# A change to a kernel

A Trainium2 kernel in raw Bass. Each change is traced through the code before it is run; then its result is given, and at the end why.

## The inputs

From the reference program:

~~~python
D_MODEL = 1024
BATCH = 1
SEQ = 512
DEPTH = 2
N_EVEN = (DEPTH + 1) // 2
N_ODD = DEPTH // 2
A_HEADS = 8
HEAD_DIM = 64
A_WIDTH = A_HEADS * HEAD_DIM
ATTN_BLOCK = 128
B_WIDTH = D_MODEL // 2
B_BLOCKS = 8
B_BLOCK_DIM = B_WIDTH // B_BLOCKS
CONV_WIDTH = 4
RG_C = 8.0
IN_AB = 3 * A_WIDTH + A_HEADS + 2 * B_WIDTH
C_WIDTH = 2 * D_MODEL
C_GROUPS = 8
C_GROUP_DIM = C_WIDTH // C_GROUPS
C_CHUNK = 128
MEM_LEN = 256
X_HEADS = 4
X_HEAD_DIM = D_MODEL // X_HEADS
N_GROUPS = 4
EXPERTS_PER_GROUP = 8
N_EXPERTS = N_GROUPS * EXPERTS_PER_GROUP
TOP_K = 2
D_EXPERT = D_MODEL // 2
EPS = 1e-6
kernel_name = "hybrid_fox_rglru_gmlp_hmoe"
~~~

The reference program's inputs, by name, type and shape:

~~~text
x: float32 [1, 512, 1024]
mem: float32 [1, 256, 1024]
norm_mix: float32 [2, 1024]
norm_cross: float32 [2, 1024]
norm_mem: float32 [2, 1024]
norm_ffn: float32 [2, 1024]
ab_w_in: float32 [1, 1024, 2568]
ab_f_bias: float32 [1, 8]
ab_q_gain: float32 [1, 64]
ab_k_gain: float32 [1, 64]
ab_conv_w: float32 [1, 4, 512]
ab_conv_b: float32 [1, 512]
ab_wa: float32 [1, 8, 64, 64]
ab_ba: float32 [1, 512]
ab_wx: float32 [1, 8, 64, 64]
ab_bx: float32 [1, 512]
ab_lambda: float32 [1, 512]
ab_w_out: float32 [1, 1024, 1024]
c_w_in: float32 [1, 1024, 4096]
c_b_in: float32 [1, 4096]
c_v_gain: float32 [1, 2048]
c_w_s: float32 [1, 8, 128, 128]
c_b_s: float32 [1, 8, 128]
c_w_out: float32 [1, 2048, 1024]
x_wq: float32 [2, 1024, 1024]
x_wkv: float32 [2, 1024, 2048]
x_wo: float32 [2, 1024, 1024]
x_q_gain: float32 [2, 256]
x_k_gain: float32 [2, 256]
moe_wg: float32 [2, 1024, 4]
moe_bg: float32 [2, 4]
moe_we: float32 [2, 1024, 32]
moe_be: float32 [2, 32]
moe_w_gate: float32 [2, 32, 1024, 512]
moe_w_up: float32 [2, 32, 1024, 512]
moe_w_down: float32 [2, 32, 512, 1024]
~~~

## The kernel

This version passes the check below. Parts that the changes do not touch are left out, as marked.

~~~python
from contextlib import ExitStack
import concourse.bass as bass
from concourse import mybir
F32 = mybir.dt.float32
F32R = mybir.dt.float32r
U32 = mybir.dt.uint32
I32 = mybir.dt.int32
ACT = mybir.ActivationFunctionType
ALU = mybir.AluOpType
AX = mybir.AxisListType
P = 128
D = 1024
KD = D // P
T = 512
TM = T // P
# ... lines 16 to 23 left out
X_HEADS, X_DIM = 4, 256
A_W = A_HEADS * A_DIM
B_W = 512
CONV = 4
RG_C = 8.0
C_W = 2048
C_GROUPS, C_DIM = 8, 256
GROUPS, PER_GROUP = 4, 8
EXPERTS = GROUPS * PER_GROUP
FE = 512
KF = FE // P
SLOTS = 64
CAP = 56
PASSES = -(-T // CAP)
BIG = 1e30
PAIRS = EXPERTS // 2
BATCHES = PAIRS // 2
STAGES = 6
OVER = 26
GATE, UP, TURN, Y, GATHER, MIX, SEL = 0, 1, 2, 3, 5, 6, 5
FIRST_BANKS = (GATHER, Y, MIX + 1, TURN)
LAST_MIX = ((6, 7, 5, 1), (2, 4, 3, 0))
# ... lines 46 to 53 stand in the diff
THIN = (KD - 1) * 2 * ROUTES + ROUTES + P
STEPS = 4
def dense_plan():
    plan, unit = {}, 0
    for layer in range(LAYERS):
        dense = ([("in", 10), ("out", 4)] if layer % 2 == 0 else [("cin", 16), ("cout", 8)])
        for name, units in dense + [("kv", 6), ("xq", 4), ("kv3", 2), ("xo", 4)]:
            plan[name, layer] = (unit, units)
            unit += units
        plan["moe", layer] = (unit, EXPERTS * 6)
        unit += EXPERTS * 6
    return plan
PLAN = dense_plan()
def filled(b):
    return SLOTS if b < 2 else CAP
# ... lines 69 to 83 stand in the diff
    return where, nth, prev
SLOT, NTH_LOAD, USED_BY = ring_plan()
STEP0 = {}
_steps = 0
for _key, (_u, _n) in PLAN.items():
    if _key[0] != "moe":
        STEP0[_key] = _steps
        _steps += STEPS * _n
def steps_of(name):
    return 16 if name == "cout" else 8
def first_step(name, layer, c):
    return STEP0["kv3", layer] if (name, c) == ("kv", 3) else STEP0[name, layer] + steps_of(name) * c
def round_plan():
    names, half = [], {}
    for l in range(LAYERS):
        names += [("nmix", l, m) for m in range(TM)]
        if l % 2 == 0:
            fox = [(("f", l, 0), 0), (("in", l, 0), 1), (("in", l, 1), 0), (("in", l, 2), 1), (("cT", l, 0), 0),
                   (("qT", l, 0), 0), (("kT", l, 0), 0), (("in", l, 3), 1)]
            fox += [(("top", l, r), 0) for r in range(4)] + [(("in", l, 4), 0)]
# ... lines 104 to 123 left out
        names += [("route", l, 0), ("logits", l, 0), ("rank", l, 0), ("total", l, 0)]
        half["route", l, 0] = 0
    nth, used = {}, [0, 0]
    last = 1
    for name in names:
        half.setdefault(name, 1 - last)
        last = half[name]
        nth[name] = used[last]
        used[last] += 1
    return {name: i for i, name in enumerate(names)}, half, nth
# ... lines 134 to 137 left out
PLAIN = {}
for _name in ROUND:
    if _name[0] not in DENSE and _name[0] != "mix":
        PLAIN[_name] = len(PLAIN)
# ... lines 142 to 146 left out
for _name, _parts, _shape in (("fbias", A_HEADS, (1,)), ("qg", A_DIM, (1,)), ("kg", A_DIM, (1,)),
# ... lines 148 to 150 left out
                              ("rbias", P, (LAYERS, GROUPS + EXPERTS))):
# ... lines 152 to 156 left out
def program(nc, A, out):
    ctx = ExitStack()
    with ctx:
# ... lines 160 to 166 left out
        def sb(name, shape, dt=F32, over=None, skip=0):
            if over is None:
                off = at[0]
                at[0] += -(-width(shape) // 32) * 32
            else:
                off = spot[over][0] + skip
                assert skip + width(shape) <= spot[over][1], (name, over)
            spot[name] = (off, width(shape))
            return nc.alloc_sbuf_tensor_at(name, shape, dt, offset=off)
        def sem(name):
            return ctx.enter_context(nc.semaphore(name))
        x = sb("x", [P, TM, D])
        ring = sb("ring", [P, RING, UNIT])
# ... lines 180 to 182 left out
        slot6 = sb("slot6", [P, UNIT], over="split_buf")
        acts = sb("acts", [P, 8192])
        ah = sb("ah", [P, KD, T], F32R, over="acts")
        al = sb("al", [P, KD, T], F32R, over="acts", skip=16384)
        nat = sb("nat", [P, 2, D])
        slot7 = sb("slot7", [P, UNIT], over="nat")
        gain = sb("gain", [P, 2, D])
        slot8 = sb("slot8", [P, UNIT], over="gain")
        ident = sb("ident", [P, P])
        before = sb("before", [P, P], F32R)
# ... lines 193 to 197 left out
        ids = sb("ids", [P, EXPERTS])
        fold = sb("fold", [2 * ROUTES, ROUTES])
        halfp = sb("halfp", [P, 32])
        onecol = sb("onecol", [P, 1])
        ss = sb("ss", [P, 32])
        rstd = sb("rstd", [P, 32])
        norms = sb("norms", [P, 4, 3, TM])
        mean, vnorm, rnorm, epsn = (norms[:, j, :, :] for j in range(4))
        gcols = sb("gcols", [P, 3 * LAYERS * KD])
        rx = sb("rx", [P, TM])
        xms = sb("xms", [P, 2, TM])
        xrs = sb("xrs", [P, TM])
        grow = sb("grow", [P, LAYERS, KD])
        nmax = sb("nmax", [P, 32])
        rsum = sb("rsum", [P, 32])
        rinv = sb("rinv", [P, 32])
        work = sb("work", [P, 2048])
        slot9 = sb("slot9", [P, UNIT], over="work")
        extra = sb("extra", [P, 16384])
        small = sb("small", [P, PACKED])
        assert at[0] <= nc.sbuf_usable_end, (at[0], nc.sbuf_usable_end)
# ... lines 219 to 224 stand in the diff
            if len(shape) == 2:
                v = v.rearrange("p (a b) -> p a b", b=shape[1])
            return v
        fbias = sm("fbias")
        convw, convb, bab, bxb, lam = sm("convw"), sm("convb"), sm("bab"), sm("bxb"), sm("lam")
        xqg, xkg, gcol, ub, vg, rbias = sm("xqg"), sm("xkg"), sm("gcol"), sm("ub"), sm("vg"), sm("rbias")
        qkg = sb("qkg", [P, 2])
# ... lines 232 to 238 stand in the diff
        rrow = sb("rrow", [P, T], over="thin_w")
        assert at[0] <= nc.sbuf_usable_end, (at[0], nc.sbuf_usable_end)
        E = 1024
        qT = sb("qT", [P, A_PAIRS, T], over="extra", skip=0)
        kT = sb("kT", [P, A_PAIRS, T], over="extra", skip=8 * E)
        qTr = sb("qTr", [P, A_PAIRS, T], F32R, over="extra", skip=16 * E)
        kTr = sb("kTr", [P, A_PAIRS, T], F32R, over="extra", skip=24 * E)
        v0 = sb("v0", [P, TM, A_W], over="extra", skip=32 * E)
        xbT = sb("xbT", [P, 4, T], over="extra", skip=40 * E)
        gbT = sb("gbT", [P, 4, T], over="extra", skip=48 * E)
        kn = sb("kn", [P, TM, A_W], over="extra", skip=56 * E)
        pt0 = sb("pt0", [P, PT_COLS], over="acts", skip=8 * E)
        pt1 = sb("pt1", [P, PT_COLS], over="acts", skip=24 * E)
        pt2 = sb("pt2", [P, PT_COLS], over="nat")
        pt3 = sb("pt3", [P, PT_COLS], over="extra", skip=56 * E)
        negcr = sb("negcr", [P, T], F32R, over="nat", skip=5 * E)
        negm = sb("negm", [P, T], F32R, over="extra", skip=61 * E)
        ov = sb("ov", [P, 2, T], over="work", skip=4096)
        osum = sb("osum", [P, T], over="work")
# ... lines 258 to 263 left out
        negc = sb("negc", [A_HEADS, T], over="work")
        zf = sb("zf", [A_HEADS, T], over="work", skip=2048)
        ef = sb("ef", [A_HEADS, T], over="work", skip=4096)
        assert at[0] <= nc.sbuf_usable_end, (at[0], nc.sbuf_usable_end)
        v1 = sb("v1", [P, TM, C_W], over="extra", skip=0)
        uT = sb("uT", [P, 16, T], over="extra", skip=32 * E)
        gh = sb("gh", [P, 16, T], F32R, over="acts")
        gl = sb("gl", [P, 16, T], F32R, over="extra", skip=32 * E)
        vbias = sb("vbias", [P, 2048], over="nat")
        wsT = sb("wsT", [P, C_GROUPS, P], over="wblk")
        wsn = sb("wsn", [P, C_GROUPS, P], over="acts", skip=28 * E)
        bs = sb("bs", [P, C_GROUPS, P], over="work", skip=4096)
        gt = sb("gt", [P, 2, T], over="work")
        vjunk = sb("vjunk", [P, T], over="extra", skip=36 * E)
        mem = sb("mem", [P, MM, D], over="nat")
        mem_junk = sb("mem_junk", [P, D], over="wblk")
        mh = sb("mh", [P, KD, MEM], F32R, over="extra", skip=0)
        ml = sb("ml", [P, KD, MEM], F32R, over="extra", skip=8 * E)
        xkn = sb("xkn", [P, MM, D], over="extra", skip=24 * E)
        xkT = sb("xkT", [P, KD, MEM], over="extra", skip=32 * E)
        xv = sb("xv", [P, MM, D], over="extra", skip=40 * E)
# ... lines 285 to 310 stand in the diff
        te = sb("te", [P, 2, TM, 2], over="extra", skip=11 * E + 128)
        tew = sb("tew", [P, 2, TM, 4], F32R, over="extra", skip=11 * E + 192)
        xg = sb("xg", [P, 2, KD, 4 * SLOTS], over="extra", skip=12 * E)
        yh = sb("yh", [P, D], F32R, over="acts", skip=0)
        yl = sb("yl", [P, D], F32R, over="acts", skip=4 * E)
        selT = sb("selT", [P, 2, T], F32R, over="acts", skip=8 * E)
        oh = sb("oh", [P, 2, TM, 4 * SLOTS], F32R, over="acts", skip=12 * E)
        sg = sb("sg", [P, FE], over="acts", skip=20 * E)
        hh = sb("hh", [P, FE], over="acts", skip=22 * E)
        hT = sb("hT", [P, KF, 2 * SLOTS], over="acts", skip=24 * E)
        tabw = sb("tabw", [P, EXPERTS, TM, 4], F32R, over="extra", skip=28 * E)
# ... lines 322 to 332 stand in the diff
        stage_used = sem("stage_used")
        consts_ready = sem("consts_ready")
        params = sem("params_loaded")
        x_loaded = [sem(f"x_loaded{m}") for m in range(TM)]
        squares = sem("squares")
        norm_rstd = sem("norm_rstd")
        var_ready, rstd_ready = sem("var_ready"), sem("rstd_ready")
        hi_ready = sem("hi_ready")
        sq_ready, sq_used = sem("sq_ready"), sem("sq_used")
        heads_ready = sem("heads_ready")
        res_added = sem("res_added")
        out_stored = sem("out_stored")
        S = {n: sem(n) for n in (
            "small_loaded0 small_loaded1 small_loaded2 small_hi small_lo "
            "f_z f_e f_ln negc_ready v_ready xb_ready sp_e sp_ln xc_ready rg_sig rg_l rg_exp rg_var "
            "rg_sqrt rec_ready rec_hi rec_lo gate_ready "
            "rows_clear c_rows fs_done fe_done fo_done fo_copied fo_ready fo_hi fo_lo q_turned q_out s_done mx_done p_done pn_done pt_done pt_copied o_done o_hi o_copied "
            "gains_loaded gains_loaded2 gains_turned gains_ready f_scaled k_rounded k_copied gb_scaled u_scaled u_out blocks_loaded mem_loaded spatial_done v_pre v_out vbias_loaded bs_loaded v_scaled ws_loaded ws_masked ws_turned wsT_ready gt_ready gt_hi gt_lo "
            "g_sub g_exp e_sub e_exp cnt_ready tab_ready "
            "small_scaled x_half xt_turned xt_hi xt_lo half_squares x_rstd xn_hi xn_lo xn_low tabw_ready lg_copied oh_tile oh_ready x_gathered xg_ready sel_done selT_ready slot_w wcol_ready silu_done "
            "h_ready hT_done hT_ready yh_ready y_split mixed y_added half_down half_mixed half_out"
        ).split()}
        over_full = [sem(f"over_full{l}") for l in range(LAYERS)]
        over_step = [sem(f"over_step{l}") for l in range(LAYERS)]
        chain, achain, pchain = sem("dve_chain"), sem("act_chain"), sem("pool_chain")
        settled = sem("settled")
# ... lines 359 to 371 left out
                      "out": (A["ab_w_out"][0], 512 * c),
                      "cin": (A["c_w_in"][0], 512 * ((c + 4) % 8)),
                      "kv": (A["x_wkv"][l], 512 * c),
                      "kv3": (A["x_wkv"][l], 512 * 3),
                      "xq": (A["x_wq"][l], 512 * c),
                      "xo": (A["x_wo"][l], 512 * c)}[name]
            k0 = 4 * ((u + 1) % 2) if name == "out" else 4 * (u % 2)
            return kcols(w, col, 512)[:, k0:k0 + 4], 512
        def row_bcast(v, n):
            return v.rearrange("(a n) -> a n", a=1).to_broadcast([P, n])
        def expert_unit(l, q, j):
            stage, p = divmod(j, 2)
            if stage < 4:
                w = A["moe_w_gate" if stage < 2 else "moe_w_up"]
                src = w[l][bass.ds(q * 2 + p, 1)].rearrange("a (p k) f -> p (a k) f", p=P)
                return src[:, 4 * (stage % 2):4 * (stage % 2) + 4], 512
            src = A["moe_w_down"][l][bass.ds(q * 2 + p, 1)].rearrange("a (p k) f -> p (a k) f", p=P)
            return src[:, 2 * (stage - 4):2 * (stage - 4) + 2], 1024
        def units_before(unit):
            dense = sum(min(max(unit - u, 0), n) for (name, _), (u, n) in PLAN.items() if name != "moe")
# ... lines 392 to 398 stand in the diff
        def by_row(v):
            return v.rearrange("p (c k) -> p k c", k=KD)
        def half_by_row(v, c):
            return by_row(v)[:, :, 64 * c:64 * (c + 1)]
        def half_row(v, c):
            return v.rearrange("p (k c) -> p k c", k=KD)[:, :, 64 * c:64 * (c + 1)]
        def after(eng, s, n):
            if not isinstance(n, int) or n > 0:
                eng.wait_ge(s, n)
        def nats_upto(kind, l):
            done = NORMS[:NORMS.index((kind, l)) + 1]
            return sum(MM if k == "mem" else TM for k, _ in done)
        def settle(eng):
            eng.sem_inc(settled, 1)
        def first_bank(name):
            return 4 * HALF[name] + (TURN_BANK[name[:2]][name[2]] if name[:2] in TURN_BANK else 0)
        def round_done(eng, name):
            if name[0] in DENSE:
                eng.wait_ge(w_used, first_step(*name) + steps_of(name[0]))
            else:
                eng.wait_ge(acc_done, PLAIN[name] + 1)
# ... lines 420 to 438 left out
        def split_hi(act, pos, upto):
            for t in range(pos, upto):
                unit, s = unit_of_step(t)
# ... lines 442 to 444 left out
                if s == 0:
                    act.wait_ge(ring_full[SLOT[unit]], 16 * NTH_LOAD[unit])
                after(act, w_used, t - STAGE + 1)
                act.activation(wh[:, t % STAGE, :], ring[:, SLOT[unit], 512 * s:512 * (s + 1)],
                               ACT.Copy, **({} if g is None else dict(scale=g))).then_inc(wh_ready, 1)
            return max(pos, upto)
        def split_lo(dve, pos, upto):
            for t in range(pos, upto):
                unit, s = unit_of_step(t)
                dve.wait_ge(wh_ready, t + 1)
                g = gain_of_step(t)
                if g is None:
                    dve.tensor_tensor(wl[:, t % STAGE, :], ring[:, SLOT[unit], 512 * s:512 * (s + 1)],
                                      wh[:, t % STAGE, :].bitcast(F32), ALU.subtract).then_inc(wl_ready, 1)
                else:
                    dve.scalar_tensor_tensor(out=wl[:, t % STAGE, :], in0=ring[:, SLOT[unit], 512 * s:512 * (s + 1)], scalar=g,
# ... lines 461 to 469 left out
        items_x = [(h, i) for h in range(X_HEADS) for i in range(TM)]
        N_ITEMS = len(items_x)
# ... lines 472 to 477 left out
        def fox_scores(u):
            return 4 + 2 * (u % 2)
        def fox_out(g):
            return 2 * (g % 2)
        @block.sync
        def _(sp):
            def free_slot(unit, l):
                user = USED_BY[unit]
                if user is not None:
                    dense, moe = units_before(user + 1)
                    if dense > units_before(user)[0]:
                        sp.wait_ge(wl_ready, STEPS * dense)
                    else:
                        sp.wait_ge(stage_used, (moe + 1) // 2)
                elif SLOT[unit] == RING:
                    sp.wait_ge(w_used, STEPS * units_before(unit)[0])
                elif SLOT[unit] == RING + 1:
                    sp.wait_ge(acc_done, PLAIN["nmem", l, MM - 1] + 1)
                    sp.wait_ge(squares, nats_upto("mem", l))
# ... lines 497 to 506 stand in the diff
                sp.dma_start(slot(u, cols), src).then_inc(ring_full[SLOT[u]], 16)
            sp.dma_start(x[:, 0, :], x_in[:, 0, :]).then_inc(x_loaded[0], 16)
            load_dense("in", 0, 0)
            for m in range(1, TM):
                sp.dma_start(x[:, m, :], x_in[:, m, :]).then_inc(x_loaded[m], 16)
            for (name, l), (u0, n) in PLAN.items():
                if name != "moe":
                    for u in range(u0 + (1 if name in ("in", "cin") else 0), u0 + n):
                        load_dense(name, l, u)
                    continue
                for q in range(PAIRS):
                    for j in range(2 * STAGES):
                        u = u0 + 2 * STAGES * q + j
                        free_slot(u, l)
                        src, cols = expert_unit(l, q, j)
                        sp.dma_start(slot(u, cols), src).then_inc(ring_full[SLOT[u]], 16)
                if l + 1 < LAYERS:
                    load_dense("cin", l + 1, PLAN["cin", l + 1][0])
                sp.wait_ge(S["tab_ready"], l + 1)
                n = sp.value_load(mosti[0:1, 0:1], min_val=0, max_val=T)
                with sp.If(n > CAP):
                    with sp.Fori(1, PASSES) as c:
                        with sp.If(n > c * CAP):
                            sp.wait_ge(stage_used, STAGES * PAIRS * (l + 1))
                            with sp.Fori(0, PAIRS) as e:
                                for part, k in enumerate((0, 10, 12)):
                                    sp.wait_ge(over_step[l], c * (OVER * PAIRS) + e * OVER + (1 - OVER * PAIRS + k))
                                    for j in range(4):
                                        src, cols = expert_unit(l, e, 4 * part + j)
                                        sp.dma_start(slot(u0 + OVER_AT[j], cols), src).then_inc(over_full[l], 16)
                            sp.wait_ge(over_step[l], c * (OVER * PAIRS) + 1)
                            settle(sp)
                        sp.nop()
                sp.nop()
            for m in range(TM):
                sp.wait_ge(S["half_out"], TM * (LAYERS - 1) + m + 1)
                sp.dma_start(x_out[:, m, 0:512], x[:, m, 0:512]).then_inc(out_stored, 16)
            sp.wait_ge(out_stored, 2 * 16 * TM)
        @block.tensor
        def _(pe):
# ... lines 547 to 588 left out
            def norm_T(kind, l, tiles):
                for m in tiles:
# ... lines 591 to 607 left out
                    mm.then_inc(acc_done, 1)
# ... lines 609 to 621 left out
            def thin_f(l):
                b = begin(("f", l, 0))
                pe.wait_ge(S["small_lo"], 1)
# ... lines 625 to 631 left out
                norm_row(l, b + 1).then_inc(acc_done, 1)
# ... lines 633 to 643 left out
            def first_turns(l):
                begin(("route", l, 0))
                for m in range(TM):
                    x_turn(l, 0, m)
            def routing(l):
# ... lines 649 to 656 left out
                pe.wait_ge(S["small_lo"], l + 2)
# ... lines 658 to 666 left out
                products(1, 1, (2, 4)).then_inc(acc_done, 1)
                b = begin(("logits", l, 0))
                for m in range(TM):
                    if m < TM - 1:
                        pe.wait_ge(S["lg_copied"], (TM - 1) * l + m + 1)
                    else:
                        wait_taken(pe, ("route", l, 0))
                    mm = pe.matmul(ps[:, b, m * P:m * P + ROUTES], lgT[:, m * P:(m + 1) * P], fold[:, :], start=True, stop=True)
                mm.then_inc(acc_done, 1)
# ... lines 676 to 678 left out
                flat = cnt[:, :, :].rearrange("p m e -> p (m e)")
                mm = pe.matmul(ps[:, b, 0:TM * EXPERTS], before[:, :], flat, start=True, stop=False)
                for m in range(1, TM):
                    mm = pe.matmul(ps[:, b, m * EXPERTS:TM * EXPERTS], ones[:, :], flat[:, 0:(TM - m) * EXPERTS],
                                   start=False, stop=(m == TM - 1))
                mm.then_inc(acc_done, 1)
                b = begin(("total", l, 0))
                for m in range(TM):
                    mm = pe.matmul(ps[:, b, 0:EXPERTS], ones[:, :], cnt[:, m, :], start=(m == 0), stop=(m == TM - 1))
                mm.then_inc(acc_done, 1)
                idle_products(first_bank(("rank", l, 0)) + 2, 5)
            def fox(l):
                def c_turn():
# ... lines 692 to 696 left out
                    mm.then_inc(acc_done, 1)
                def heads_turn(name, src, n):
# ... lines 699 to 703 left out
                    mm.then_inc(acc_done, 1)
                def row_of(h):
                    return identr[:, h:h + 1].to_broadcast([P, P])
                def tops(r):
                    def run():
# ... lines 709 to 724 left out
                        mm.then_inc(acc_done, 1)
                    return run
                def m_turn():
# ... lines 728 to 732 left out
                    mm.then_inc(acc_done, 1)
# ... lines 734 to 769 left out
                for g in range(2):
# ... lines 771 to 773 left out
                    mm.then_inc(acc_done, 1)
# ... lines 775 to 788 left out
            def gmlp(l):
                pe.wait_ge(S["y_added"], TM * PAIRS * l)
                def row():
                    b = begin(("rrow", l, 0))
                    norm_row(l, b).then_inc(acc_done, 1)
# ... lines 794 to 821 left out
            def cross(l):
# ... lines 823 to 827 left out
                def k_turn(r):
                    def run():
# ... lines 830 to 835 left out
                        mm.then_inc(acc_done, 1)
# ... lines 837 to 839 left out
                t0, h0, q0 = N_ITEMS * l, X_HEADS * l, KD * l
# ... lines 841 to 857 left out
                def transposes(n):
# ... lines 859 to 864 left out
                    mm.then_inc(S["pt_done"], 1)
                def values(h):
# ... lines 867 to 874 left out
                    mm.then_inc(S["o_done"], 1)
# ... lines 876 to 886 left out
                for n in range(N_ITEMS):
                    if n + SCORES < N_ITEMS:
                        scores(n + SCORES)
                    if n + 1 < N_ITEMS:
# ... lines 891 to 897 left out
                def first():
                    pe.wait_ge(S["p_done"], t0 + N_ITEMS)
                    heads_out(0)()
                def last_values():
                    values(X_HEADS - 1)
                    heads_out(1)()
                dense("xo", l, 0, ah, al, between={0: first, 1: lambda: transposes(N_ITEMS - 1), 2: last_values, 4: heads_out(2),
# ... lines 905 to 960 left out
            def experts(l):
                u0 = PLAN["moe", l][0]
# ... lines 963 to 965 left out
                def unit(q, stage, p):
                    return u0 + 2 * STAGES * q + 2 * stage + p
                def loaded(q, stage):
                    for p in range(2):
                        u = unit(q, stage, p)
                        pe.wait_ge(ring_full[SLOT[u]], 16 * NTH_LOAD[u])
                    return lambda p: slot(unit(q, stage, p), 512 if stage < 4 else 1024)
# ... lines 973 to 1011 left out
                def do_slots(q):
# ... lines 1013 to 1015 left out
                    elif q == 0:
# ... lines 1017 to 1032 left out
                def do_hidden(q, bank, part):
# ... lines 1034 to 1037 left out
                    elif part == 0:
# ... lines 1039 to 1110 left out
                pe.wait_ge(S["tab_ready"], l + 1)
                n = pe.value_load(mosti[0:1, 0:1], min_val=0, max_val=T)
                pair(PAIRS - 1)
                with pe.If(n > CAP):
                    pe.wait_ge(S["y_added"], TM * PAIRS * (l + 1))
                    with pe.Fori(1, PASSES) as c:
                        with pe.If(n > c * CAP):
                            with pe.Fori(0, PAIRS) as e:
# ... lines 1119 to 1134 left out
                                hidden_in(GATE, 0, 0, 0, lambda p: slot(u0 + OVER_AT[p], 512))
                                hidden_in(GATE, 0, 0, 1, lambda p: slot(u0 + OVER_AT[2 + p], 512)).then_inc(over_step[l], 1)
                                pe.wait_ge(over_step[l], at_(11))
                                fetched(1)
                                hidden_in(UP, 0, 0, 0, lambda p: slot(u0 + OVER_AT[p], 512))
                                hidden_in(UP, 0, 0, 1, lambda p: slot(u0 + OVER_AT[2 + p], 512)).then_inc(over_step[l], 1)
# ... lines 1141 to 1144 left out
                                down(0, lambda p: slot(u0 + OVER_AT[p], 1024))
                                down(1, lambda p: slot(u0 + OVER_AT[2 + p], 1024)).then_inc(over_step[l], 1)
# ... lines 1147 to 1170 left out
        def _(act):
# ... lines 1172 to 1186 left out
            def tile_square(kind, src, m, throwaway):
# ... lines 1188 to 1190 left out
                act.activation(throwaway[:, :], src[:, m, :], ACT.Square, scale=float(D) ** -0.5,
                               accum_out=mean[:, i, m:m + 1]).then_inc(squares, 1)
            def x_square(event, m):
                act.wait_ge(res_added, TM * event + m + 1)
                tile_square("cross", x, m, junk)
            def x_square_after_experts(l, m):
                act.wait_ge(S["y_added"], TM * (PAIRS * (l + 1) - 1) + m + 1)
                tile_square("mix", x, m, junk)
# ... lines 1199 to 1208 left out
            def mem_squares(l):
                act.wait_ge(S["mem_loaded"], 16 * (l + 1))
                for m in range(MM):
                    tile_square("mem", mem, m, mem_junk if l % 2 == 0 else junk)
            sqs = [0]
            def head_squares(name, tiles, dim):
                b = round_done(act, name)
                for m in (range(tiles) if type(tiles) is int else tiles):
                    after(act, sq_used, sqs[0] - 1)
                    act.activation(sq[:, sqs[0] % 2, :], ps[:, b + m, :], ACT.Square,
                                   scale=float(dim) ** -0.5).then_inc(sq_ready, 1)
                    sqs[0] += 1
            def copy_out(name, dst, tiles, kind):
                b = round_done(act, name)
                act.wait_ge(norm_rstd, nats_upto(kind, name[1]))
                for m in tiles:
                    kw = dict(scale=rnorm[:, KINDS.index(kind), m:m + 1])
# ... lines 1226 to 1228 left out
            def fox(l, square):
                act.wait_ge(consts_ready, 2)
                act.wait_ge(S["f_scaled"], 1)
                act.activation(thin_view(0)[:, :, 0:A_HEADS], wsmall[:, :, 0:A_HEADS], ACT.Copy)\
# ... lines 1233 to 1246 left out
                def q_round():
                    b = round_done(act, ("qT", l, 0))
                    for g in range(A_PAIRS):
                        act.activation(qTr[:, g, :], ps[:, b + g, :], ACT.Copy, scale=qg[:, :])
                def q_out():
                    b = round_done(act, ("qT", l, 0))
                    for g in range(A_PAIRS):
                        ins = act.activation(qT[:, g, :], ps[:, b + g, :], ACT.Copy, scale=qg[:, :])
# ... lines 1255 to 1257 left out
                def k_copy():
                    b = round_done(act, ("kT", l, 0))
                    act.wait_ge(S["k_rounded"], 1)
                    for g in range(A_PAIRS):
                        ins = act.activation(kT[:, g, :], ps[:, b + g, :], ACT.Copy, scale=kg[:, :])
# ... lines 1263 to 1277 left out
                for g, (dst, bias) in enumerate(((xbT, bab), (iT, bxb))):
                    b = round_done(act, ("rg", l, g))
                    for m in range(4):
                        ins = act.activation(dst[:, m, :], ps[:, b + m, :], ACT.Tanh, bias=bias[:, m:m + 1], scale=0.5)
                    ins.then_inc(took(("rg", l, g)), 1)
                def decay(m):
                    def run():
# ... lines 1285 to 1288 left out
                        act.activation(tanhs[:, m % 2, :], xbT[:, m, :], ACT.Tanh, scale=-1.0).then_inc(S["rg_exp"], 1)
# ... lines 1290 to 1323 left out
            def gmlp(l, square):
                def v_part(c, m):
                    def run():
# ... lines 1327 to 1329 left out
                        act.activation(vjunk[:, :], v1[:, m, c * 512:(c + 1) * 512], ACT.Square,
# ... lines 1331 to 1358 left out
            def cross(l):
# ... lines 1360 to 1369 left out
                t0, h0, q0 = N_ITEMS * l, X_HEADS * l, KD * l
                def turned(j):
                    act.wait_ge(S["q_turned"], q0 + j + 1)
                    act.activation(xqT[:, j, :], ps[:, Q_BANK[j], :], ACT.Copy, scale=xqg[:, l, j % 2:j % 2 + 1])\
# ... lines 1374 to 1384 left out
                def exps(n):
                    act.wait_ge(S["mx_done"], t0 + n + 1)
                    if n >= 4:
                        act.wait_ge(S["pt_done"], t0 + n - 3)
                    act.activation(prob[:, n % 4, :], ps[:, SCORE_BANK[n % SCORES], 0:MEM], ACT.Exp, bias=nmax[:, n:n + 1],
                                   accum_out=rsum[:, n:n + 1]).then_inc(S["p_done"], 1)
                def copies(n):
                    h, i = items_x[n]
                    act.wait_ge(S["pt_done"], t0 + n + 1)
                    if h >= 2:
                        act.wait_ge(S["o_done"], h0 + h - 1)
                    act.activation(ptX[h % 2][:, :, i * P:(i + 1) * P],
                                   ps[:, PT_BANK[n % 2], 0:MEM].rearrange("p (j n) -> p j n", n=P),
                                   ACT.Copy).then_inc(S["pt_copied"], 1)
                def output_hi(h, part):
                    act.wait_ge(S["o_done"], h0 + h + 1)
                    act.activation(ah[:, 2 * h + part, :], ps[:, O_BANK + part, :], ACT.Copy).then_inc(S["o_hi"], 1)
                def last_hi():
                    for part in range(2):
                        output_hi(X_HEADS - 1, part)
                for n in range(2):
                    exps(n)
                for n in range(N_ITEMS):
                    if n + 2 < N_ITEMS:
                        exps(n + 2)
                    copies(n)
                    if n % 2 and n < 8:
                        turned(4 + n // 2)
                    if n % TM in (1, 2) and n > 2:
                        output_hi(n // TM - 1, n % TM - 1)
                split(("xo", l), 0, {4: last_hi})
                split(("xo", l), 1, {4: lambda: small_hi(l)})
# ... lines 1417 to 1423 stand in the diff
                    bank = m if c == 0 else m % 3
                    act.activation(ah[:, 4 * c:4 * c + 4, m * P:(m + 1) * P],
                                   ps[:, bank, :].rearrange("p (k n) -> p k n", n=P), ACT.Copy).then_inc(S["xt_hi"], 1)
                for m in range(TM):
                    act.wait_ge(S["x_half"], TM * l + m + 1)
                    square(0, m)
                for m in range(TM):
                    high(0, m)
                for m in range(TM):
                    xn_high(0, m)
                act.wait_ge(res_added, TM * (2 * l + 1) + 1)
                square(1, 0)
                for m in range(3):
                    high(1, m)
                act.wait_ge(res_added, TM * (2 * l + 1) + 2)
                square(1, 1)
                high(1, 3)
                for m in range(2, TM):
                    square(1, m)
            def xn_high(c, m):
                act.activation(half_row(xnh[:, m, :], c), half_by_row(x[:, m, :], c), ACT.Copy).then_inc(S["xn_hi"], 1)
            def small_hi(l):
                act.wait_ge(S["small_scaled"], l + 1)
                act.activation(thin_view(0), wsmall[:, :, :], ACT.Copy).then_inc(S["small_hi"], 1)
            def silu():
                return act.activation(sg[:, :], ps[:, GATE, :], ACT.Silu, scale=wcol[:, 1:2])
# ... lines 1450 to 1455 left out
            def experts(l):
# ... lines 1457 to 1460 left out
                act.activation(gee[:, :, :], ge[:, :, :], ACT.Exp).then_inc(S["g_exp"], 1)
                act.wait_ge(S["e_sub"], l + 1)
                act.activation(ex[:, :, :], ed[:, :, :], ACT.Exp).then_inc(S["e_exp"], 1)
                def gathered(b, block, bank):
                    act.wait_ge(S["x_gathered"], 4 * (b0 + b) + block + 1)
                    for kk in range(2):
                        k = 2 * block + kk
                        n = filled(b)
                        ins = act.activation(by_expert(xg[:, b % 2, k, :], n), by_expert(ps[:, bank, kk * 256:(kk + 1) * 256], n),
                                             ACT.Copy, scale=grow[:, l, k:k + 1])
# ... lines 1471 to 1506 left out
                act.wait_ge(S["tab_ready"], l + 1)
                n = act.value_load(mosti[0:1, 0:1], min_val=0, max_val=T)
                pair(PAIRS - 1)
                with act.If(n > CAP):
                    with act.Fori(1, PASSES) as c:
                        with act.If(n > c * CAP):
                            with act.Fori(0, PAIRS) as e:
                                at_ = lambda k: c * (OVER * PAIRS) + e * OVER + (1 - OVER * PAIRS + k)
                                act.wait_ge(over_step[l], at_(4))
                                for k in range(KD):
                                    ins = act.activation(xg[:, 0, k, 0:P], ps[:, MIX + k // 4, k % 4 * P:(k % 4 + 1) * P],
                                                         ACT.Copy, scale=grow[:, l, k:k + 1])
# ... lines 1519 to 1533 left out
            for l in range(LAYERS):
                def x_tile(m):
                    if l == 0:
                        act.wait_ge(x_loaded[m], 16)
                        tile_square("mix", x, m, junk)
# ... lines 1539 to 1549 left out
        def _(dve):
# ... lines 1551 to 1606 left out
            def residual(name, cols, last, tiles=range(TM)):
                b = round_done(dve, name)
                c = name[2]
                for m in tiles:
                    xs = x[:, m, c * cols:(c + 1) * cols]
                    ins = dve.tensor_tensor(xs, ps[:, b + m, 0:cols], xs, ALU.add)
                    if last:
                        ins.then_inc(res_added, 1)
                if last and tiles[-1] == TM - 1:
                    dve.engine_nop().then_inc(took(name), 1)
                elif not last:
                    ins.then_inc(took(name), 1)
            def fox(l):
                dve.wait_ge(S["small_loaded0"], 16)
                dve.tensor_tensor(wsmall[:, :, 0:A_HEADS], wsmall[:, :, 0:A_HEADS],
                                  gcols[:, 0:KD].unsqueeze(2).to_broadcast([P, KD, A_HEADS]), ALU.mult).then_inc(S["f_scaled"], 1)
                dve.wait_ge(S["small_hi"], 1)
                dve.tensor_tensor(thin_view(1)[:, :, 0:A_HEADS], wsmall[:, :, 0:A_HEADS],
                                  thin_view(0)[:, :, 0:A_HEADS].bitcast(F32), ALU.subtract).then_inc(S["small_lo"], 1)
# ... lines 1626 to 1628 left out
                link(dve.tensor_scalar(qg[:, :], qg[:, :], float(A_DIM) ** -0.5, None, ALU.mult))
                link(dve.tensor_scalar(bab[:, :], bab[:, :], 0.5, None, ALU.mult))
                link(dve.tensor_scalar(bxb[:, :], bxb[:, :], 0.5, None, ALU.mult))
                link(dve.tensor_scalar(xqg[:, :, :], xqg[:, :, :], float(X_DIM) ** -0.5, None, ALU.mult))
# ... lines 1633 to 1849 left out
            def cross(l):
                last = ("out", l, 1, 512) if l % 2 == 0 else ("cout", l, 1, 512)
                args = (MM, 2, X_DIM)
                xkh = lambda c: lambda: head_scales(("kv", l, c), *args, lambda m: xkn[:, m, 512 * c:512 * (c + 1)])
                split(("kv", l), 0, {3 + m: (lambda m=m: residual(last[:3], last[3], True, (m,))) for m in range(TM)})
# ... lines 1855 to 1876 left out
                t0, h0 = N_ITEMS * l, X_HEADS * l
# ... lines 1878 to 1890 left out
                def last_lo():
                    for part in range(2):
                        output_lo(X_HEADS - 1, part)
                for n in range(SCORES):
                    maxima(n)
                for n in range(N_ITEMS):
                    normalise(n)
                    if n + SCORES < N_ITEMS:
# ... lines 1899 to 1902 left out
                def small_scale():
                    dve.wait_ge(S[f"small_loaded{l + 1}"], 32)
                    dve.tensor_tensor(wsmall[:, :, :], wsmall[:, :, :],
# ... lines 1906 to 1919 left out
                split(("xo", l), 1, {2: small_scale, 3: half_added, 6: lambda: small_lo(l)})
# ... lines 1921 to 1932 left out
                b = round_done(dve, ("route", l, 0)) + 3
                for m in range(TM):
                    ins = dve.tensor_copy(lgT[:, m * P:(m + 1) * P], ps[0:2 * ROUTES, b, m * P:(m + 1) * P])
                    ins.then_inc(S["lg_copied"] if m < TM - 1 else took(("route", l, 0)), 1)
            def tb(j):
                return tab[:, :, :, j].rearrange("p e m -> p m e")
            def small_lo(l):
                dve.wait_ge(S["small_hi"], l + 2)
                dve.tensor_tensor(thin_view(1), wsmall[:, :, :], thin_view(0).bitcast(F32), ALU.subtract)\
                   .then_inc(S["small_lo"], 1)
            def route(l):
                dve.tensor_copy(iotac[:, :], iota[:, :])
                b = round_done(dve, ("logits", l, 0))
                for m in range(TM):
                    dve.wait_ge(S["x_rstd"], TM * l + m + 1)
                    ins = dve.scalar_tensor_tensor(out=lg[:, m, :], in0=ps[:, b, m * P:m * P + ROUTES], scalar=xrs[:, m:m + 1],
# ... lines 1949 to 1952 left out
                link(dve.tensor_reduce(gmax[:, :], lg[:, :, 0:GROUPS], AX.X, ALU.max))
                link(dve.tensor_tensor(gbest[:, :, :], lg[:, :, 0:GROUPS], gmax[:, :].unsqueeze(2).to_broadcast(four),
                                       ALU.is_equal))
                link(dve.scalar_tensor_tensor(out=gcode[:, :, :], in0=gbest[:, :, :], scalar=float(2 * GROUPS),
                                              in1=ids[:, 0:GROUPS].unsqueeze(1).to_broadcast(four),
                                              op0=ALU.mult, op1=ALU.subtract))
                link(dve.tensor_reduce(gtop[:, :], gcode[:, :, :], AX.X, ALU.max))
                link(dve.tensor_tensor(goff[:, :, :], gtop[:, :].unsqueeze(2).to_broadcast(four), gcode[:, :, :], ALU.subtract))
                link(dve.scalar_tensor_tensor(out=emask[:, :, :].rearrange("p m (g j) -> p m g j", g=GROUPS),
                                              in0=goff[:, :, :].unsqueeze(3).to_broadcast([P, TM, GROUPS, PER_GROUP]),
                                              scalar=-2.5e37, in1=lg[:, :, GROUPS:ROUTES].rearrange("p m (g j) -> p m g j", g=GROUPS),
                                              op0=ALU.mult, op1=ALU.add))
                for m in range(TM):
                    ins = dve.max(em8[:, m, :], emask[:, m, :])
                link(ins)
                for m in range(TM):
                    ins = dve.max_index(ei8[:, m, :], em8[:, m, :], emask[:, m, :])
                link(ins)
                link(dve.tensor_copy(eid[:, :, :], ei8[:, :, 0:2]))
                both = [P, 2, TM, EXPERTS]
                link(dve.tensor_tensor(sel[:, :, :, :], ids[:, :].unsqueeze(1).unsqueeze(1).to_broadcast(both),
                                       eid[:, :, :].rearrange("p m j -> p j m").unsqueeze(3).to_broadcast(both), ALU.is_equal))
                dve.tensor_tensor(cnt[:, :, :], sel[:, 0, :, :], sel[:, 1, :, :], ALU.add).then_inc(S["cnt_ready"], 1)
                dve.tensor_tensor(ge[:, :, :], lg[:, :, 0:GROUPS], gmax[:, :].unsqueeze(2).to_broadcast(four),
                                  ALU.subtract).then_inc(S["g_sub"], 1)
                dve.tensor_tensor(ed[:, :, :], em8[:, :, 1:2], em8[:, :, 0:1], ALU.subtract).then_inc(S["e_sub"], 1)
                b = round_done(dve, ("rank", l, 0))
                dve.scalar_tensor_tensor(out=tb(0), in0=ps[:, b, 0:TM * EXPERTS].rearrange("p (m e) -> p m e", e=EXPERTS),
                                         scalar=1.0, in1=cnt[:, :, :].bitcast(F32), op0=ALU.add, op1=ALU.mult)\
                   .then_inc(took(("rank", l, 0)), 1)
                wait_taken(dve, ("rank", l, 0))
            def token_weights(l):
                dve.wait_ge(S["g_exp"], l + 1)
                link(dve.tensor_reduce(gw[:, :, 0], gee[:, :, :], AX.X, ALU.add))
                link(dve.reciprocal(gw[:, :, :], gw[:, :, :]))
                dve.wait_ge(S["e_exp"], l + 1)
                link(dve.tensor_scalar(w01[:, :, 0:1], ex[:, :, :], 1.0, None, ALU.add))
                link(dve.reciprocal(w01[:, :, 0:1], w01[:, :, 0:1]))
                link(dve.tensor_tensor(gw[:, :, :], gw[:, :, :], xrs[:, :].unsqueeze(2), ALU.mult))
                link(dve.tensor_tensor(w01[:, :, 0:1], w01[:, :, 0:1], gw[:, :, :], ALU.mult))
                link(dve.tensor_tensor(w01[:, :, 1:2], w01[:, :, 0:1], ex[:, :, :], ALU.mult))
            def slot_table(l):
                full = [P, TM, EXPERTS]
                link(dve.tensor_tensor(rt1[:, :, :], sel[:, 0, :, :], w01[:, :, 0:1].to_broadcast(full), ALU.mult))
                link(dve.tensor_tensor(rt2[:, :, :], sel[:, 1, :, :], w01[:, :, 1:2].to_broadcast(full), ALU.mult))
                link(dve.tensor_tensor(tb(1), rt1[:, :, :], rt2[:, :, :], ALU.add))
                link(dve.tensor_copy(tabw[:, :, :, 0], tab[:, :, :, 1]))
                each = xrs[:, :].unsqueeze(1).to_broadcast([P, EXPERTS, TM])
# ... lines 2001 to 2004 left out
            def most_slots(l):
                b = round_done(dve, ("total", l, 0))
                link(dve.tensor_reduce(most[:, :], ps[:, b, 0:EXPERTS], AX.X, ALU.max))
# ... lines 2008 to 2010 left out
                dve.engine_nop().then_inc(S["tab_ready"], 1)
# ... lines 2012 to 2034 left out
            def experts(l):
# ... lines 2036 to 2110 left out
                with dve.If(n > CAP):
                    with dve.Fori(1, PASSES) as c:
                        with dve.If(n > c * CAP):
                            dve.tensor_scalar(iotac[:, :], iotac[:, :], float(CAP), None, ALU.add)
# ... lines 2115 to 2142 left out
            for l in range(LAYERS):
# ... lines 2144 to 2146 left out
                route(l)
                experts(l)
        @block.gpsimd
        def _(pool):
# ... lines 2151 to 2155 left out
            pool.dma_start(wsmall[:, :, 0:A_HEADS], kcols(A["ab_w_in"][0], 3 * A_W, A_HEADS)).then_inc(S["small_loaded0"], 16)
# ... lines 2157 to 2185 left out
            def constants():
# ... lines 2187 to 2197 left out
                link(pool.iota(ids[:, :], pattern=[[1, EXPERTS]], base=0, channel_multiplier=0,
# ... lines 2199 to 2205 left out
            for l in range(LAYERS):
# ... lines 2207 to 2239 left out
                pool.wait_ge(S["o_copied"], 2 * X_HEADS * (l + 1))
                pool.dma_start(wsmall[:, :, 0:GROUPS], A["moe_wg"][l].rearrange("(k p) n -> p k n", p=P))\
                    .then_inc(S[f"small_loaded{l + 1}"], 16)
                pool.dma_start(wsmall[:, :, GROUPS:36], A["moe_we"][l].rearrange("(k p) n -> p k n", p=P))\
                    .then_inc(S[f"small_loaded{l + 1}"], 16)
                pool.wait_ge(S["half_squares"], 2 * TM * l + TM)
# ... lines 2246 to 2248 left out
                for m in range(TM):
                    pool.wait_ge(S["half_squares"], 2 * TM * l + TM + m + 1)
                    link(pool.tensor_tensor(xrs[:, m:m + 1], xms[:, 0, m:m + 1], xms[:, 1, m:m + 1], ALU.add))
                    pool.tensor_tensor(xrs[:, m:m + 1], xrs[:, m:m + 1], halfp[:, 0:1], ALU.pow).then_inc(S["x_rstd"], 1)
                if l + 1 < LAYERS:
                    wait_taken(pool, ("route", l, 0))
# ... lines 2255 to 2289 left out
def kernel(**inputs):
# ... lines 2291 to 2295 left out
    out = nc.dram_tensor("out_x", (1, T, D), F32, kind="ExternalOutput").ap()
# ... lines 2297 to 2299 left out
~~~

## The check

Each version is built for the chip and then run in the instruction-level simulator with its race detector on. The run must end, and the outputs must be finite and agree with the reference within bounds. A version can fail by a data race, a semaphore race, a deadlock, NaN or inf, wrong values, a read of memory that it has not written, or a refusal by the build. The simulator fills memory that was never written with NaN and refuses most reads of bytes that still belong to an earlier tile.

## Change 1, to the kernel above

~~~diff
--- before.py
+++ after.py
@@ -46,8 +46,9 @@
 RING = 6
 MOE_RING = 11
 MOE_ORDER = (0, 1, 2, 3, 4, 5, 8, 6, 7, 9, 10)
-AHEAD = 5
-OVER_AT = (0, 1, 4, 5)
+AHEAD = 4
+ONCE = MOE_RING
+OVER_AT = (0, 1, 2, 3)
 UNIT = 2048
 STAGE = 3
 ROUTES = GROUPS + EXPERTS
@@ -69,15 +70,16 @@
 def by_expert(ap, n):
     return ap.rearrange("p (e s) -> p e s", s=SLOTS)[:, :, 0:n]
 def ring_plan():
-    where, nth, last, prev, loads = {}, {}, {}, {}, [0] * MOE_RING
+    where, nth, last, prev, loads = {}, {}, {}, {}, [0] * (MOE_RING + 1)
     for (name, layer), (u0, n) in PLAN.items():
         if name == "moe":
-            for s in range(RING, MOE_RING):
+            for s in range(RING, MOE_RING + 1):
                 last.pop(s, None)
         for unit in range(u0, u0 + n):
             s = (unit + AHEAD * layer) % RING
             if name == "moe":
-                s = MOE_ORDER[(unit - u0) % MOE_RING]
+                i = unit - u0
+                s = ONCE if i == MOE_RING else MOE_ORDER[(i - (i > MOE_RING)) % MOE_RING]
                 s = (u0 + AHEAD * layer + s) % RING if s < RING else s
             loads[s] += 1
             where[unit], nth[unit], prev[unit], last[s] = s, loads[s], last.get(s), unit
@@ -219,6 +221,7 @@
         junk = sb("junk", [P, D], over="work")
         prob = sb("prob", [P, 4, MEM], over="work")
         sq = sb("sq", [P, 2, 512], over="work", skip=4096)
+        half_junk = sb("half_junk", [P, 512], over="extra", skip=18 * 1024)
         def sm(name):
             lo, n, parts, shape = PACK[name]
             v = small[0:parts, lo:lo + n]
@@ -232,7 +235,7 @@
         qg, kg = qkg[:, 0:1], qkg[:, 1:2]
         lam2 = sb("lam2", [P, 4])
         spl = sb("spl", [P, 4])
-        wsmall = sb("wsmall", [P, KD, 36], over="work", skip=4096)
+        wsmall = sb("wsmall", [P, KD, 36], over="extra", skip=22 * 1024)
         gstage = sb("gstage", [LAYERS * KD, P], over="work", skip=7168)
         gstage2 = sb("gstage2", [2 * LAYERS * KD, P], over="work", skip=7680)
         thin_w = sb("thin_w", [P, THIN], F32R)
@@ -285,26 +288,26 @@
         xqT = sb("xqT", [P, KD, T], over="extra", skip=48 * E)
         xqn = sb("xqn", [P, TM, D], over="extra", skip=16 * E)
         ptX = [sb(f"ptX{h}", [P, MM, T], over="extra", skip=4 * h * E) for h in range(2)]
-        lg = sb("lg", [P, TM, 36], over="extra", skip=0)
-        gmax = sb("gmax", [P, TM], over="extra", skip=1 * E)
-        gbest = sb("gbest", [P, TM, 4], over="extra", skip=1 * E + 128)
-        gcode = sb("gcode", [P, TM, 4], over="extra", skip=1 * E + 256)
-        gtop = sb("gtop", [P, TM], over="extra", skip=1 * E + 384)
-        ge = sb("ge", [P, TM, 4], over="extra", skip=1 * E + 448)
-        gee = sb("gee", [P, TM, 4], over="extra", skip=1 * E + 512)
-        gw = sb("gw", [P, TM, 1], over="extra", skip=1 * E + 576)
-        goff = sb("goff", [P, TM, 4], over="extra", skip=1 * E + 640)
-        em8 = sb("em8", [P, TM, 8], over="extra", skip=1 * E + 832)
-        ei8 = sb("ei8", [P, TM, 8], U32, over="extra", skip=2 * E)
-        w01 = sb("w01", [P, TM, 2], over="extra", skip=2 * E + 128)
-        ed = sb("ed", [P, TM, 1], over="extra", skip=2 * E + 192)
-        ex = sb("ex", [P, TM, 1], over="extra", skip=2 * E + 256)
-        eid = sb("eid", [P, TM, 2], over="extra", skip=2 * E + 320)
-        emask = sb("emask", [P, TM, EXPERTS], over="extra", skip=3 * E)
-        sel = sb("sel", [P, 2, TM, EXPERTS], over="extra", skip=4 * E)
-        cnt = sb("cnt", [P, TM, EXPERTS], F32R, over="extra", skip=6 * E)
-        rt1 = sb("rt1", [P, TM, EXPERTS], over="extra", skip=7 * E)
-        rt2 = sb("rt2", [P, TM, EXPERTS], over="extra", skip=7 * E + 512)
+        lg = sb("lg", [P, TM, 36], over="extra", skip=20 * E)
+        gmax = sb("gmax", [P, TM], over="extra", skip=21 * E)
+        gbest = sb("gbest", [P, TM, 4], over="extra", skip=21 * E + 128)
+        gcode = sb("gcode", [P, TM, 4], over="extra", skip=21 * E + 256)
+        gtop = sb("gtop", [P, TM], over="extra", skip=21 * E + 384)
+        ge = sb("ge", [P, TM, 4], over="extra", skip=21 * E + 448)
+        gee = sb("gee", [P, TM, 4], over="extra", skip=21 * E + 512)
+        gw = sb("gw", [P, TM, 1], over="extra", skip=21 * E + 576)
+        goff = sb("goff", [P, TM, 4], over="extra", skip=21 * E + 640)
+        em8 = sb("em8", [P, TM, 8], over="extra", skip=21 * E + 832)
+        ei8 = sb("ei8", [P, TM, 8], U32, over="extra", skip=22 * E)
+        w01 = sb("w01", [P, TM, 2], over="extra", skip=22 * E + 128)
+        ed = sb("ed", [P, TM, 1], over="extra", skip=22 * E + 192)
+        ex = sb("ex", [P, TM, 1], over="extra", skip=22 * E + 256)
+        eid = sb("eid", [P, TM, 2], over="extra", skip=22 * E + 320)
+        emask = sb("emask", [P, TM, EXPERTS], over="extra", skip=23 * E)
+        sel = sb("sel", [P, 2, TM, EXPERTS], over="extra", skip=24 * E)
+        cnt = sb("cnt", [P, TM, EXPERTS], F32R, over="extra", skip=26 * E)
+        rt1 = sb("rt1", [P, TM, EXPERTS], over="extra", skip=27 * E)
+        rt2 = sb("rt2", [P, TM, EXPERTS], over="extra", skip=27 * E + 512)
         tab = sb("tab", [P, EXPERTS, TM, 2], over="extra", skip=9 * E)
         most = sb("most", [P, 1], over="extra", skip=11 * E)
         mosti = sb("mosti", [P, 1], I32, over="extra", skip=11 * E + 64)
@@ -322,11 +325,12 @@
         wcol = sb("wcol", [P, 2], over="acts", skip=26 * E)
         iotac = sb("iotac", [P, SLOTS], over="extra", skip=10 * E)
         slot10 = sb("slot10", [P, UNIT], over="extra")
+        slot11 = sb("slot11", [P, UNIT], over="acts")
         lgT = sb("lgT", [2 * ROUTES, T], over="extra", skip=12 * E)
         xnl = sb("xnl", [P, TM, D], F32R, over="extra", skip=32 * E)
         xnh = sb("xnh", [P, TM, D], F32R, over="extra", skip=48 * E)
         ps = ctx.enter_context(nc.psum_tensor("ps", [P, 8, 512], F32))
-        ring_full = [sem(f"ring_full{i}") for i in range(MOE_RING)]
+        ring_full = [sem(f"ring_full{i}") for i in range(MOE_RING + 1)]
         wh_ready, wl_ready, w_used = sem("wh_ready"), sem("wl_ready"), sem("w_used")
         acc_done = sem("acc_done")
         taken = [sem("taken0"), sem("taken1")]
@@ -392,7 +396,7 @@
             return dense, unit - dense
         def slot(unit, cols):
             s = SLOT[unit]
-            mine = ring[:, s, :] if s < RING else (slot6, slot7, slot8, slot9, slot10)[s - RING][:, :]
+            mine = ring[:, s, :] if s < RING else (slot6, slot7, slot8, slot9, slot10, slot11)[s - RING][:, :]
             return mine.rearrange("p (k n) -> p k n", n=cols)
         def thin_view(part):
             return thin_w[:, 0:KD * 2 * ROUTES].rearrange("p (k n) -> p k n", n=2 * ROUTES)[:, :, part * ROUTES:(part + 1) * ROUTES]
@@ -497,10 +501,11 @@
                 elif SLOT[unit] == RING + 2:
                     sp.wait_ge(S["rec_ready"], 4)
                 elif SLOT[unit] == RING + 3:
-                    sp.wait_ge(S["half_squares"], 2 * TM * (l + 1))
-                    sp.wait_ge(S["small_lo"], l + 2)
+                    sp.wait_ge(S["pt_done"], N_ITEMS * (l + 1))
                 elif SLOT[unit] == RING + 4:
-                    sp.wait_ge(S["tab_ready"], l + 1)
+                    sp.wait_ge(S["o_done"], X_HEADS * (l + 1))
+                elif SLOT[unit] == ONCE:
+                    sp.wait_ge(acc_done, PLAIN["route", l, 0] + 1)
             def load_dense(name, l, u):
                 free_slot(u, l)
                 src, cols = dense_unit(name, l, u - PLAN[name, l][0])
@@ -1417,7 +1422,7 @@
                 n = 2 * TM * l
                 def square(c, m):
                     after(act, S["half_squares"], n + TM * c + m)
-                    act.activation(junk[:, 0:512], x[:, m, 512 * c:512 * (c + 1)], ACT.Square, scale=float(D) ** -0.5,
+                    act.activation(half_junk[:, :], x[:, m, 512 * c:512 * (c + 1)], ACT.Square, scale=float(D) ** -0.5,
                                    accum_out=xms[:, c, m:m + 1]).then_inc(S["half_squares"], 1)
                 def high(c, m):
                     act.wait_ge(S["xt_turned"], n + TM * c + m + 1)
~~~

### Trace

1. The diff, in order.
 - `AHEAD` 5→4, new `ONCE` = 11, `OVER_AT` (0,1,2,3).
 - `ring_plan`: twelve load counters; MoE unit 11 goes to `ONCE`, later units shift back by one.
 - `half_junk` [P,512] at extra 18–20 KiB.
 - `wsmall` moves from work+4096 to extra+22 KiB.
 - Router scratch (`lg` to `rt2`) moves from extra 0–8 KiB to 20–28 KiB.
 - `slot11` over acts bytes 0–8191; `ring_full` gets 12 semaphores; `slot()` gets a sixth entry.
 - `free_slot`: slot9 waits on `pt_done`, slot10 on `o_done`, `ONCE` on `acc_done` of the route round.
 - `square` writes `half_junk`.

2. Ring arithmetic. The MoE has 32·6 = 192 units.
 - i=0..10 give `MOE_ORDER` 0,1,2,3,4,5,8,6,7,9,10. i=11 gives slot 11.
 - i=12 gives (12−1)%11 = 0, position 0. i=191 gives 190%11 = 3, position 3.
 - Does the next layer's dense ring start on the oldest position? The first `cin` unit is u0+192 in layer 1: (u0+192+4)%6 = (u0+4)%6, so position 4. Its last MoE user has (i−1)%11 = 4, i=181; positions 0 to 3 were used by 188 to 191. `AHEAD` 4 matches the new tail.
 - In layer 1 both the MoE base and the dense rule carry +4, so they agree.

3. Overflow slots. `load_dense("cin", ...)` is issued before the `If(n > CAP)` block and fills position 4. `OVER_AT` = (0,1,2,3) names units i=0..3, positions 0 to 3. No overlap with the prefetched unit. Every consumer uses `u0 + OVER_AT[...]`, so SP and PE agree.

4. Counters for slot 11. `loads` has 12 entries, and the pop range reaches `RING..MOE_RING` inclusive, so `prev` is None in both layers and `free_slot` reaches `elif SLOT[unit] == ONCE`. The wait on PE is `16 * NTH_LOAD[u]`: 16 in layer 0, 32 in layer 1, on its own semaphore. `slot()` index 11−6 = 5 is `slot11`. The key `PLAIN["route", l, 0]` is the tuple that `round_done` uses for the same round. For the reused slots, `stage_used` at (moe+1)//2 counts units in issue order and does not depend on the slot, so the shift does not disturb it.

5. Can SP now block the machine? Units 6 to 11 go to slots 8,6,7,9,10,11. Their waits concern rec/gmlp data, dense use, `pt_done` = 16(l+1), `o_done` = 4(l+1) and the route round. All xo units were issued before any MoE unit, so the cross section finishes without these loads. The route round needs `wsmall`, which Pool's queue fetches. Two of the waits became earlier events, and the new one precedes the experts that need slot 11. No cycle.

6. slot9, work 0–8 KiB, released at the last transpose. Who still touches work?
 - `prob` is 4·256·4 = 4 KiB. Its final reader is that transpose (`mm.then_inc(S["pt_done"], 1)`), and `exps` and `normalise` of item 15 come before it.
 - `sq` serves head squares, finished before the scores that use their norms.
 - `junk`: `square` was the late writer, and it now writes `half_junk`. `x_square` belongs to the start of cross; the "mix" squares follow the experts.
 - `wsmall` has left work.
 The two old waits covered `junk` and `wsmall`, and by what precedes the squares also `prob`, which `pt_done` now covers, so dropping them with the moves is matched.

7. slot10, extra 0–8 KiB, released by `o_done`. Its previous holders are `ptX0` (0–4 KiB) and `ptX1` (4–8 KiB), read by `values`. The fourth head's increment means all were read, since the Trainium skill's TensorE page says matmuls complete in program order. The router scratch that used to fill these bytes now starts at 20 KiB; `tab` begins at 9 KiB, `lgT` at 12 KiB. Nothing printed writes 0–8 KiB between this point and the experts.

8. `wsmall` at extra 22528, 8·36·4 = 1152 bytes, ending at 23680.
 - Layer 0 start: does `qTr` (16–24 KiB) overwrite it too soon? `qTr` plane 3 is 22–24 KiB, written by `q_round` after the qT round. The f round comes earlier on PE and waits `small_lo` ≥ 1, whose DVE subtract follows `small_hi`. Both readers are finished.
 - Later load: `pool.wait_ge(S["o_copied"], 2 * X_HEADS * (l + 1))` stands before it. `xqn` (16–32 KiB) was read by the q turns, each of which precedes its head's scores and so that head's output. Closed.
 - After: `ei8`, `w01`, `ex`, `eid` (22 KiB on) and `emask` (23 KiB) share these bytes. `route` runs on DVE after the logits round, which needs `small_lo` ≥ l+2, which itself waited for ACT's `small_hi`.

9. `half_junk` at 18–20 KiB lies in `xqn` tile 0 (16–20 KiB). The first `square` waits `x_half`, an xo result, so the q turns are over. Successive squares are chained by `after(act, S["half_squares"], ...)`. `wsmall` at 22 KiB and `lg` at 20 KiB are not touched. 512 elements match `x[:, m, 512*c:512*(c+1)]`.

10. Router scratch against `xg`. `xg` is 2·8·256·4 = 16 KiB at 12–28 KiB; buffer 1 is 20–28 KiB, the scratch range itself. Buffer 0 (12–20 KiB) meets only `half_junk` and `lgT`. Could ACT fill buffer 1 before DVE finishes `slot_table`, which reads `sel`, `w01`, `rt1` and `rt2`? `gathered(1, ...)` waits `x_gathered` ≥ 4(b0+1)+1, so PE must have gathered batch 1 from its `oh` tiles. PE's reads of `cnt` (rank, total) come earlier on its queue, and DVE waits for ACT's exps of `ge` and `ed` (`g_exp`, `e_exp`) in `token_weights`. The pair schedule and the order of batch 1's tiles against `slot_table` are left out. ACT's `silu` uses `wcol`, derived from the table, and pair 0's `silu` would ordinarily precede ACT's `gathered(1, ...)`. No printed line shows the reverse. Layout inside: `rt2` ends at 28 KiB, where `tabw` starts; `sel` 24–25 and `cnt` 26–26.5 KiB do not collide.

11. slot11 over acts 0–8 KiB is `ah[:, 0:4]`, and later `yh` and `yl`. `ah` is read by PE in the router products and by DVE for the low parts. The route increment sits on the last `products(1, 1, (2, 4))`, and those products consume the low parts, so both readers are past. `idle_products` follows the rank and total rounds; its operands are left out. `yh` overwrites the slot after pair 0's output: unit 11 is stage 5, p=1, the closing k-half of the down product, and a full Y needs that read. `selT` (8 KiB) and `oh` (12 KiB) are clear of it.

12. Build rules. No new SBUF is allocated, as every new name is an overlay: `half_junk` and `wsmall` fit in 64 KiB extra, `slot11` in 32 KiB acts. The listed semaphores with one more stay below the 256 on the core, of which some are reserved. Operand kinds are unchanged.

13. Weighing. Slot order, counts, early releases and overlays agree on the printed lines. The riskiest access is the slot11 DMA onto `ah`, closed by `sp.wait_ge(acc_done, PLAIN["route", l, 0] + 1)`. What remains is a data race through unprinted users: `idle_products` reading `ah`, or `xg` buffer 1 against `slot_table`. The forecast is a pass.

Verdict before the run: it passes the check (chance of passing: 75 in 100).

### Result

The version passed the check. It also gave the right result on a Trainium2 chip.

## Why change 1 passed

A near version failed with a data race:

~~~text
RaceCondition: Single-core race (core 0)
WRITE(lg_146) without proper synchronization with prior op WRITE(half_junk_91) which is Activation instruction #325, but this WRITE is only synchronized with Activation instructions through #323.
Prior Instruction I-11756 : ACT Activation wait:S[half_squares]>=7 out=[dt.float32@half_junk_91_set:[[512, 128], [1, 512]], dt.float32@xms_78_set+7:[[8, 128], [1, 1]]] in=[dt.float32@x_49_set+3584:[[4096, 128], [1, 512]], 0, 0.03125, 0] func=ActivationFunctionType.Square  update:S[half_squares]++1
[cut]
~~~

From that version to this one:

~~~diff
--- before.py
+++ after.py
@@ -222,5 +222,5 @@
         prob = sb("prob", [P, 4, MEM], over="work")
         sq = sb("sq", [P, 2, 512], over="work", skip=4096)
-        half_junk = sb("half_junk", [P, 512], over="extra", skip=20 * 1024)
+        half_junk = sb("half_junk", [P, 512], over="extra", skip=18 * 1024)
         def sm(name):
             lo, n, parts, shape = PACK[name]
~~~

The weak point is the scratch that `square` writes. `half_junk` at `skip=18 * 1024` covers bytes 18432 to 20479 of `extra`. `lg` starts at 20480 and takes 4·36·4 = 576 bytes. The two only touch, so the placement line makes an order between them unnecessary.

No such order exists for every square. The printed waits let DVE write row m of `lg` after `x_rstd` ≥ TM·l+m+1. Pool gives that after `half_squares` ≥ 8l+4+m+1, which in layer 0 is 5 for row 0. The last square, m = 3 of half 1, waits for 7 and makes 8.

The near version put `half_junk` at 20 KiB, over all of `lg`. Its message names that square: `wait:S[half_squares]>=7`, output `xms_78_set+7`, Activation #325. The `lg` write was ordered only through #323. ACT's program order makes that `high(1, 3)`, with the squares of m = 2 and 3 after it. The row is not printed; row 0 is likely.

Before the change, squares wrote `junk` in `work` and `lg` lay at the start of `extra`, so the buffers were apart.

The deciding rule comes from the code and the message: overlapping buffers need an order that covers the last writer.

The trace in hindsight. Step 9 decided it: `half_junk` at 18–20 KiB leaves "`lg` at 20 KiB" untouched. It closed this by byte ranges and did not notice that the later squares are unordered with `lg`.

One step is false. Step 5 says the waits concern "rec/gmlp data". The printed ones are `w_used`, the `nmem` round with `squares`, and `rec_ready`; none is a gmlp wait.

Step 12's semaphore total was not counted. Steps 10 and 11 rested on left-out lines (the pair schedule, `idle_products`), and step 6 placed `x_square` without its call. In the simulated run the pass shows no race from the open doubts on `xg` buffer 1 and `ah`; the chip run gave the right result.

To carry over. When a change moves a throwaway output next to scratch that another engine writes, compare byte ranges first; if they overlap, check that the other engine's wait before its write covers the last throwaway write, since a per-tile wait may cover only the first.
